# A change to a kernel

A Trainium2 kernel in raw Bass. Each change is traced through the code before it is run; then its result is given, and at the end why.

## The inputs

From the reference program:

~~~python
D_MODEL = 1024
BATCH = 1
SEQ = 512
DEPTH = 2
N_MIXERS = 2
PLE_DIM = 256
ATT_HEADS = 16
ATT_HEAD_DIM = 64
ATT_WIDTH = ATT_HEADS * ATT_HEAD_DIM
QUERY_BLOCK = 128
REC_HEADS = 8
REC_KEY_DIM = 128
REC_VAL_DIM = 128
REC_WIDTH = REC_HEADS * REC_KEY_DIM
REC_VWIDTH = REC_HEADS * REC_VAL_DIM
CHUNK = 64
N_ATT_LAYERS = (DEPTH + 1) // 2
N_REC_LAYERS = DEPTH // 2
EPS = 1e-6
DEPTH_2 = 1
HEAD_DIM = 64
N_HEADS_A = 8
N_HEADS_B = 8
WIDTH_A = N_HEADS_A * HEAD_DIM
WIDTH_B = N_HEADS_B * HEAD_DIM
ROPE_DIM = HEAD_DIM // 4
ROPE_THETA = 500000.0
IDX_HEADS = 8
IDX_DIM = 64
TOPK_MAX = 256
BLOCK_Q = 128
D_FF = 4 * D_MODEL
IN_SPLITS = (WIDTH_A, WIDTH_A, WIDTH_A,
             WIDTH_B, WIDTH_B, WIDTH_B,
             IDX_HEADS * IDX_DIM, IDX_DIM,
             IDX_HEADS,
             D_MODEL, D_MODEL)
IN_COLS = sum(IN_SPLITS)
_drawn_inputs = setup_inputs
def setup_inputs(seed=0):
    out = dict(first_inputs(seed))
    for name, value in second_inputs(seed + 1).items():
        if name != "x":
            out[name + "_2"] = value
    return out
def setup_inputs(seed=0):
    import zlib
    import numpy as np
    out = dict(_drawn_inputs(seed))
    spreads = {}
    factors = {'b_ada_2': 4.807, 'g_post_mix_2': 3.677, 'g_pre_ffn_2': 3.712, 'g_post_ffn_2': 3.82}
    for name, (base, spread) in spreads.items():
        noise = np.random.default_rng([zlib.crc32(name.encode()), seed]).standard_normal(out[name].shape)
        drawn = base * np.exp(spread * noise) if base else spread * noise
        out[name] = __import__('jax').numpy.asarray(drawn.astype(out[name].dtype))
    for name, factor in factors.items():
        out[name] = (out[name] * factor).astype(out[name].dtype)
    return out
~~~

## The kernel

This version passes the check below. Parts that the changes do not touch are left out, as marked.

~~~python
from contextlib import ExitStack
import numpy as np
import concourse.bass as bass
from concourse import mybir
P = 128
T = 512
TT = T // P
D = 1024
KT = D // P
G = 512
HD = 64
NEG = -3.0e38
EPS = 1e-6
TOPK = min(256, T // 4)
# ... lines 15 to 20 stand in the diff
KOFF = [0, 128, 384, 768]
SPREAD = {4: [(), (0, 1, 2), (3, 4, 5), (6, 7)], 2: [(0, 1, 2), (3, 4, 5, 6, 7)]}
F32 = mybir.dt.float32
F32R = mybir.dt.float32r
I32 = mybir.dt.int32
ALU = mybir.AluOpType
ACT = mybir.ActivationFunctionType
AX = mybir.AxisListType
TV = "DDDDADDADDAA"
TV_T, TV_V = (0, 2, 5, 8), (4, 7, 10, 11)
MID = "AAAADDDDAAAADDDD"
MID_T = (4, 6, 12, 14)
def out_stages(l, extra):
    return [(f"outa{l}", "DDDD", 2, 0, 0), (f"pt{l}", "DD", 0, 0, 0), *extra, (f"outb{l}", "DDDD", 2, 0, 0),
            (f"mid{l}", MID, 2, 0, 0), (f"pg{l}", "A" * 8, 4, 8, 0)]
STAGES = [
    ("tv0", "AAAA", 2, 0, 0), ("v0", "AAAA", 2, 0, 0), ("fl0", "A", 0, 0, 0), ("q0", "A" * 8, 4, 0, 0), ("ka0", "AAAA", 2, 0, 0),
    ("ada_r", "A", 0, 0, 0), ("kb0", "AAAA", 2, 0, 0), ("ada_c", "A", 0, 0, 0), ("g0", "", 4, 0, 0),
    *out_stages(0, []),
    ("tv1", TV, 2, 0, 0), ("v1", "AAAA", 2, 0, 0), ("fq1", "A" * 16, 8, 8, 0), ("ada_l", "D", 0, 0, 0), ("g1", "", 4, 0, 0),
    *out_stages(1, [("modt", "A", 0, 0, 0)]),
    ("tv2", TV, 2, 0, 0), ("qi2", "AAAAAAADDDAA", 2, 4, 0), ("vb2", "AAAAAAA" * 4, 2, 0, 0), ("qka2", "A" * 16, 4, 8, 0),
    ("b2", "A" * 8, 4, 0, 0), ("ga2", "", 4, 0, 0), ("gb2", "", 4, 0, 0), ("merge2", "A" * 16, 4, 16, 8),
    ("outa2", "DDDD", 2, 0, 0), ("outb2", "DDDD", 2, 0, 0), ("norm3", "D" * 8 + "AAAA", 2, 4, 4),
    ("ffn", "AAAADDDDDDDD" * 7 + "D" * 8, 30, 28, 28),
]
BASE, WHO, _at = {}, "", [0, 0, 0, 0]
for _name, _who, *_use in STAGES:
    BASE[_name] = tuple(_at)
    WHO += _who
    _at = [a + b for a, b in zip(_at, [len(_who), *_use])]
CHUNKS = _at[1]
SLOTS = 3
def stk(i, e, u):
    return 6 * i + 2 * (2 - u) + e + 1
class Chain:
    def __init__(self, eng, sem):
        self.eng, self.sem, self.n = eng, sem, 0
    def mark(self, ins):
        self.n += 1
        ins.then_inc(self.sem, 1)
    def wait(self):
        self.eng.wait_ge(self.sem, self.n)
    def after(self, ins):
        self.mark(ins)
        self.wait()
def build(nc, a):
    ctx = ExitStack()
    with ctx:
        def sb(name, shape, dt=F32):
            return ctx.enter_context(nc.sbuf_tensor(name, shape, dt))
        def sem(name):
            return ctx.enter_context(nc.semaphore(name))
        h = sb("h", [P, TT, D])
        slots_at = nc.sbuf_base
        slots = sb("slots", [P, 4 * 4096])
        at = {x: slots_at + 4 * 4096 * j for j, x in enumerate("ABCD")}
        slot = {x: slots[:, 4096 * j:4096 * j + 4096] for j, x in enumerate("ABCD")}
        feat = {x: slot[x][:, :].rearrange("p (k t) -> p k t", k=KT) for x in "ABCD"}
# ... lines 80 to 85 left out
        wk = nc.alloc_sbuf_tensor_at("work_hi", [P, KT, T], F32, offset=y_at)
        wl = nc.alloc_sbuf_tensor_at("work_lo", [P, KT, T], F32, offset=yl_at)
        raw, wh, wlo = [], [], []
        for s in range(SLOTS):
            raw_at = nc.sbuf_base
            raw.append(sb(f"w_raw{s}", [P, 4, G]))
            wlo.append(nc.alloc_sbuf_tensor_at(f"w_lo{s}", [P, 4, G], F32R, offset=raw_at))
            wh.append(sb(f"w_hi{s}", [P, 4, G], F32R))
        beside_h = [x[:, :, :].rearrange("p a (b c) -> p (a b) c", b=2) for x in wh]
        beside_l = [x[:, :, :].rearrange("p a (b c) -> p (a b) c", b=2) for x in wlo]
        beside_r = [x[:, :, :].rearrange("p a (b c) -> p (a b) c", b=2) for x in raw]
        ev_at = nc.sbuf_base
        ev = sb("ev", [P, 4, T])
        grow_at = nc.sbuf_base
        grow = sb("gain_row", [P, D])
        mask_at = nc.sbuf_base
        mask = sb("causal_mask", [P, T])
        stick = nc.alloc_sbuf_tensor_at("stick_sums", [P, 2 * P], F32R, offset=grow_at)
        grow_r = nc.alloc_sbuf_tensor_at("stick_hi0", [P, G], F32R, offset=grow_at + 4 * G)
        ev_r = nc.alloc_sbuf_tensor_at("stick_hi1", [P, 2, T], F32R, offset=ev_at + 8 * T)
        mask_r = nc.alloc_sbuf_tensor_at("stick_hi2", [P, T], F32R, offset=mask_at)
        stick_lo = nc.alloc_sbuf_tensor_at("stick_lo", [P, 6, T], F32R, offset=at["A"])
        ident = sb("ident", [P, P])
        small = sb("small_columns", [P, P + KT])
        gain0 = small[:, P:P + KT]
        modc, c_col = small[:, 0:48], small[:, 48:56]
        g_mix, g_post_mix, g_ffn, g_post_ffn = (small[:, 56 + 8 * j:64 + 8 * j] for j in range(4))
        lb_in = small[:, 88:104].rearrange("p (l k) -> p l k", l=2)
        ocol, bfc, sel, eps = small[:, 104:105], small[:, 105:106], small[:, 106:122], small[:, 122:123]
        mods = nc.dram_tensor("mod_rows", (6, D), F32)
        lbc = sb("lb_cols", [P, 6, KT])
        stat = sb("stat", [P, 64])
        stat2 = sb("stat2", [P, 32])
        sel_neg = sb("head_select_neg", [P, 16], F32R)
        m8 = sb("max8", [P, 8])
        one_in_32 = sb("one_in_32", [P, 34])
        perm = slot["D"][:, 3072:3200]
        rope = [slot["D"][:, 2048:2560], slot["D"][:, 2560:3072]]
        dup, perm_dup = slot["D"][:, 3200:3328], slot["D"][:, 3328:3456]
        wki = slot["B"][:, 2 * D:3 * D].rearrange("p (k n) -> p k n", k=KT)
        wki_h = nc.alloc_sbuf_tensor_at("w_ki_hi", [P, KT, P], F32R, offset=at["B"] + 12288)
        wki_l = nc.alloc_sbuf_tensor_at("w_ki_lo", [P, KT, P], F32R, offset=at["B"] + 8192)
        ki_raw = feat["A"][:, 7, :]
        idx_r = [feat["B"][:, j, :] for j in range(4)]
        x_cols = feat["D"]
        ada_w = [wk[:, 0:4, :], wk[:, 4:8, :], wl[:, 0:4, :]]
        ada_acc = [wl[:, j, :] for j in range(4, 8)] + [ev[:, j, :] for j in range(4)] + [wl[:, j, :] for j in range(4, 8)]
        ada_rows = ada_acc[0]
        msum = ev[:, 0, 0:48]
        tok_p = slot["C"][:, 0:1024].rearrange("p (t d) -> p t d", t=TT)
        junk = [slot["C"][:, 2048 + D * j:3072 + D * j] for j in range(2)]
        mod_rows = slot["C"][0:48, 1024:1152]
        p_h = nc.alloc_sbuf_tensor_at("p_hi", [P, 2, T], F32R, offset=at["D"])
        p_l = nc.alloc_sbuf_tensor_at("p_lo", [P, 2, T], F32R, offset=at["D"] + 4096)
        g_row, s_row = slot["B"][:, 0:D], slot["B"][:, D:2 * D]
        g_row3, s_row3 = slot["A"][:, 0:D], slot["A"][:, D:2 * D]
        wfl = slot["B"][:, 3 * D:4 * D].rearrange("p (k n) -> p k n", k=KT)
        wfl_h = nc.alloc_sbuf_tensor_at("w_fl_hi", [P, KT, P], F32R, offset=at["B"] + 4096)
        wfl_l = nc.alloc_sbuf_tensor_at("w_fl_lo", [P, KT, P], F32R, offset=at["B"] + 8192)
        tri, ones = stick[:, 0:P], stick[:, P:2 * P]
        strict, strict_neg = grow[:, 2 * P:3 * P], grow[:, 3 * P:4 * P]
        stk_sp = [[feat["A"][:, 3 * e + u, :] for u in range(3)] for e in range(2)]
        stk_at = [[feat["A"][:, 6, :], feat["A"][:, 7, :], slot["C"][:, 0:G]],
                  [slot["C"][:, j * D:j * D + G] for j in (1, 2, 3)]]
        stk_hi = [[ev_r[:, 0, :], ev_r[:, 1, :], mask_r[:, :]], [grow_r[:, :], yh[:, 7, :], yl[:, 7, :]]]
        stk_lo = [[stick_lo[:, 3 * e + u, :] for u in range(3)] for e in range(2)]
        isc = slot["A"][:, 2048:3328]
        level = ev[:, 0, 0:192].rearrange("p (l s) -> p l s", l=6).bitcast(I32)
        r_sc = [wk[:, 4 + e, :] for e in range(2)]
        def gate1(tile):
            return wk[:, 6 + tile, :] if tile < 2 else feat["A"][:, tile - 2, :]
        r_f2 = wk[:, 0:4, :].rearrange("p a (b c) -> p (a b) c", b=2)
        r_tree = wl[:, 0:4, :].rearrange("p a (b c) -> p (a b) c", b=2)
        r_kt = [wl[:, 4 + e, 0:384] for e in range(2)]
        r_st = [[wl[:, 4 + e, 384:512]] + [wl[:, 6, (2 * e + j) * P:(2 * e + j + 1) * P] for j in range(2)] for e in range(2)]
        r_junk = wl[:, 7, 0:2 * P]
        r_near = [wl[:, 7, (2 + e) * P:(3 + e) * P] for e in range(2)]
        bias_k = nc.alloc_sbuf_tensor_at("bias_k", [P, T], F32R, offset=at["D"] + 2048 * 4)
        fox_s = [[ev[:, e, :], ev[:, 2 + e, :], feat["D"][:, 5 + e, :]] for e in range(2)]
        fox_p = [[feat["D"][:, 2 * j + e, :] for j in range(2)] for e in range(2)]
        top_s = [[ev[:, e, :], ev[:, 2 + e, :], wl[:, 4 + e, :]] for e in range(2)]
        top_p = [[wk[:, 4 + 2 * j + e, :] for j in range(2)] for e in range(2)]
        nmax, esum, rsum = stat[:, 16:24], stat[:, 48:56], stat[:, 56:64]
        ps = ctx.enter_context(nc.psum_tensor("banks", [P, 8, 512], F32))
        w_landed = [sem(f"w_landed{s}") for s in range(SLOTS)]
        w_split, w_ready, w_free = sem("w_split"), sem("w_ready"), sem("w_free")
        bank_full, free = sem("bank_full"), {"A": sem("free_act"), "D": sem("free_dve")}
        ev_free, hi_done = sem("ev_free"), sem("hi_done")
        const_in, late_in = sem("const_in"), sem("late_in")
        dve_self, act_self = sem("dve_self"), sem("act_self")
        stored = sem("stored")
        S = {}
        def sg(name):
            if name not in S:
                S[name] = sem(name)
            return S[name]
        def emptied(n):
            return free[WHO[n]], WHO[:n + 1].count(WHO[n])
        def cols(w, c0, n=G, k0=0, kn=4):
            return w[k0 * P:(k0 + kn) * P, c0:c0 + n].rearrange("(k p) n -> p k n", p=P)
        win0, wout0 = a["att_w_in"][0], a["att_w_out"][0]
        win1, wout1 = a["rec_w_in"][0], a["rec_w_out"][0]
        win2, wout2 = a["w_in_2"][0], a["w_out_2"][0]
        wada = a["w_ada_2"][0]
        wff1, wff2 = a["w_ff1_2"][0], a["w_ff2_2"][0]
        def rows_of_chunk(c):
            return 2 if c in [BASE[f"mid{l}"][1] + n for l in range(2) for n in range(2)] else 4
        ctx.enter_context(nc.allow_non_contiguous_dma(reason="small columns of gains"))
        block = ctx.enter_context(nc.Block())
        @block.sync
        def _(sp):
            count = [0]
            def slot_of():
                c = count[0]
                if c >= SLOTS:
                    sp.wait_ge(w_free, c - SLOTS + 1)
                count[0] += 1
                return c % SLOTS
            def load(src, kn=4):
                s = slot_of()
                sp.dma_start(raw[s][:, 0:kn, :], src).then_inc(w_landed[s], 16)
            def load_groups(w, n, c0=0):
# ... lines 208 to 222 left out
            first = [2 * D, 2 * D + G, 0, G, D, D + G]
            for j in range(4):
# ... lines 225 to 227 left out
                sp.dma_start(raw[s][:, 2 * (j % 2):2 * (j % 2) + 2, :], cols(win0, first[0], k0=2 * j, kn=2))\
# ... lines 229 to 231 left out
            for adas in (0, 0, 3, 0, 0, 4, 3, 3, 3, 0):
# ... lines 233 to 235 left out
                load(cols(win0, first[count[0] // 2], k0=4 * (count[0] % 2)))
# ... lines 237 to 275 left out
        @block.gpsimd
# ... lines 277 to 288 left out
        @block.tensor
        def _(pe):
# ... lines 291 to 394 left out
            def attention(x, pairs, bias, side, probs, turned, q_of, k_of, v_of):
                steps, per = 4 * pairs, pairs // 2
                for t in range(steps + 3):
                    if t < steps:
                        i, q = divmod(t, 4)
# ... lines 400 to 422 left out
                    if t >= 3:
                        b = t - 3
                        i, q = divmod(b, 4)
# ... lines 426 to 547 left out
            for i in range(4):
                q_, k_ = [feat["A"][:, 2 * i + e, :] for e in range(2)], [feat["C"][:, 2 * i + e, :] for e in range(2)]
                for s in range(8):
                    for e in range(2):
# ... lines 552 to 565 left out
                        for unit in [u] if u < 8 else [] if u == 8 else [u - 1] if u < 15 else []:
                            beside("g1", 2 * i + unit // 8, unit % 8)
# ... lines 568 to 578 left out
                for unit in (14, 15):
                    beside("g1", 2 * i + unit // 8, unit % 8)
# ... lines 581 to 606 left out
            def rope_group(n, c):
                group(n, c, True)
                for m in range(4):
                    permuted(n + 4 + m, n + m, perm, ev[:, m, :])
# ... lines 611 to 620 left out
            permuted(n + 5, n, perm, ev[:, 0, :])
            permuted(n + 6, n + 1, perm, ev[:, 1, :])
# ... lines 623 to 628 left out
            permuted(n + 10, n + 2, perm, ev[:, 2, :])
            permuted(n + 11, n + 3, perm, ev[:, 3, :])
            n, c, _, _ = BASE["vb2"]
            for m in range(TT):
                wait_bank(n)
                for ch in range(2):
                    if m == 0:
                        pe.wait_ge(w_ready, c + (ch - 1))
                    for k in range(4):
                        mm = three(bank(n), (c + ch) % SLOTS, k, xh, xl, 4 * ch + k, m, False, ch == 0 and k == 0, ch == 1 and k == 3)
                    if ch == 0 and m == TT - 1:
                        mm.then_inc(w_free, 1)
                mm.then_inc(bank_full, 1)
                if m == TT - 1:
                    pe.drain().then_inc(w_free, 1)
                pe.wait_ge(sg("ki_ready"), 1)
                pe.wait_ge(ev_free, BASE["qi2"][2] + 5 + m)
                for q in range(1, TT):
                    kw = (q + 1) * P
                    for e in range(2):
                        wait_bank(n + 2 * q + e - 1)
                    for e in range(2):
                        hs = slice(HD * e, HD * e + HD)
                        pe.matmul(bank(n + 2 * q + e - 1)[:, 0:kw], feat["A"][hs, m, q * P:q * P + P], ki_raw[hs, 0:kw],
                                  start=True, stop=True).then_inc(bank_full, 1)
                n += 7
            n0, c0, u0, _ = BASE["qka2"]
            for g in range(2):
                rope_group(n0 + 8 * g, c0 + 2 * g)
            n0, c0, _, _ = BASE["b2"]
            for g in range(2):
                group(n0 + 4 * g, c0 + 2 * g, True)
            all_banks_free("merge2")
            attention("top", 4, False, "ga2", top_s, top_p, lambda i: feat["B"][:, i, :], lambda i: feat["B"][:, 4 + i, :],
                      lambda j, hd: tok["C"][:, j, HD * hd:HD * hd + HD])
            def unit_bank(e, j, t0):
                u, o = STK_UNIT[j]
                return ps[:, 3 * e + u, o + (t0 - j) * P:o + (TT - j) * P]
            def stick_scores(i, j, stop):
                qs, ks = feat["D"][:, i, :], feat["D"][:, 4 + i, :]
                for e in range(2):
                    hs = slice(HD * e, HD * e + HD)
                    mm = pe.matmul(unit_bank(e, j, j), ks[hs, j * P:j * P + P], qs[hs, j * P:T], start=True, stop=stop)
                    if stop and j < 3:
                        mm.then_inc(sg("stk_z"), 1)
            def stick_first(i, u):
                if i > 0:
                    pe.wait_ge(sg("stk_att"), stk(i - 1, 1, u))
                for j in [j for j in reversed(range(TT)) if STK_UNIT[j][0] == u]:
                    stick_scores(i, j, True)
            def stick_sums(i, j):
                pe.wait_ge(sg("stk_sp"), stk(i, 1, STK_UNIT[j][0]))
                stick_scores(i, j, False)
                for e in range(2):
                    for j2 in range(j, TT):
                        u, o = STK_UNIT[j2]
                        cut = slice(o, o + (TT - j2) * P)
                        pe.matmul(unit_bank(e, j, j2), tri if j2 == j else ones, stk_hi[e][u][:, cut], start=False, stop=False)
# ... lines 687 to 711 stand in the diff
                    for e in range(2):
                        hs, v0 = slice(HD * e, HD * e + HD), G + i * P + HD * e
                        u, o = STK_UNIT[j]
                        pe.wait_ge(sg("stk_att"), stk(i, e, u))
# ... lines 716 to 723 stand in the diff
            for g in range(4):
                group(n0 + 4 * g, c0 + g, True, act_h=yh, act_l=yl, a0=4 * (g % 2), chunks=1)
            groups("outa2", 1, False, ready=(sg("merged"), 0))
            group_by_halves(BASE["outb2"][0], BASE["outb2"][1], xh, xl)
            n0, c, _, _ = BASE["norm3"]
            for t in range(2):
                turn(n0 + 2 * t, t, tok["D"], (sg("norm3_xn"), t + 1))
            def half_of(half, m, ch):
                cut, s, w = slice(2 * half * P, 2 * half * P + 2 * P), (c + ch) % SLOTS, slice(m * P, m * P + P)
                out = bank(n0 + 8 + m)[:, cut]
                for k in range(4):
                    pe.matmul(out, wh[s][:, k, w], xh[:, 4 * ch + k, cut], start=ch == 0 and k == 0, stop=False)
                    pe.matmul(out, wh[s][:, k, w], xl[:, 4 * ch + k, cut], start=False, stop=False)
                    mm = pe.matmul(out, wlo[s][:, k, w], xh[:, 4 * ch + k, cut], start=False, stop=ch == 1 and k == 3)
                return mm
            pe.wait_ge(*emptied(n0 + 3))
            for ch in range(2):
                pe.wait_ge(w_ready, c + (ch - 1))
                for m in range(4):
                    half_of(0, m, ch)
                turn(n0 + 4 + 2 * ch, 2 + ch, tok["D"], (sg("norm3_xn"), ch + 3))
            pe.wait_ge(*emptied(n0 + 7))
            for m in range(4):
                half_of(1, m, 0)
                half_of(1, m, 1).then_inc(bank_full, 1)
            for ch in range(2):
                pe.drain().then_inc(w_free, 1)
            n, c, _, _ = BASE["ffn"]
            u0 = BASE["norm3"][2]
            for i in range(1, 9):
                if i < 8:
                    group(n, c, True)
                    n, c = n + 4, c + 2
                if i > 0:
                    pe.wait_ge(ev_free, u0 + 4 * i + 4)
                    for g in range(2):
                        group(n + 4 * g, c + g, False, act_h=yh, act_l=yl, a0=4 * ((i - 1) % 2), chunks=1)
                    n, c = n + 8, c + 2
        @block.scalar
        def _(act):
            A = Chain(act, act_self)
            highs = [0]
            def high(c):
                assert c == highs[0], (c, highs[0])
                highs[0] += 1
                s = c % SLOTS
                act.wait_ge(w_landed[s], 16 * (c // SLOTS + 1))
                kn = rows_of_chunk(c)
                act.activation(wh[s][:, 0:kn, :], raw[s][:, 0:kn, :], ACT.Copy).then_inc(w_split, 1)
            def high_after(name, d=0):
                high(BASE[name][1] + d + 2)
            def empty(n, dst, func=ACT.Copy, **kw):
                act.wait_ge(bank_full, n + 1)
                act.activation(dst, ps[:, n % 8, :], func, **kw).then_inc(free["A"], 1)
            def empty_to_ev(n, u, func=ACT.Copy, **kw):
                act.wait_ge(ev_free, u + 1)
                empty(n, ev[:, u % 4, :], func, **kw)
            squares = []
            def square(name, src, total, to=None):
# ... lines 783 to 787 left out
                squares.append((sg(name + "_squared"), 1 + sum(x[0] is sg(name + "_squared") for x in squares)))
# ... lines 789 to 823 left out
            def out_and_ple(l):
# ... lines 825 to 872 left out
                def square_of_half(m):
                    half, t = divmod(m, 4)
# ... lines 875 to 923 left out
                g, th = feat["A"][:, tile, :], feat["B"][:, tile, :]
# ... lines 925 to 991 left out
            act.dma_start(ev[:, 0, 0:192], a["c_levels"]).then_inc(sg("level_in"), 16)
# ... lines 993 to 1042 left out
            def rope_group(name, g, dst, scale):
                n, u = BASE[name][0] + 8 * g, BASE[name][2] + 4 * g
                high_after(name, 2 * g)
                for m in range(4):
                    empty_to_ev(n + m, u + m, scale=scale)
                high_after(name, 2 * g + 1)
                for m in range(4):
                    empty(n + 4 + m, dst(m))
            n, _, u, _ = BASE["qi2"]
            high_after("qi2", 0)
            for m in range(4):
                empty_to_ev(n + m, u + m)
            empty(n + 4, ki_raw)
            high_after("qi2", 1)
            for m, b in enumerate((5, 6, 10, 11)):
                empty(n + b, feat["A"][:, m, :])
            n = BASE["vb2"][0]
            for m in range(TT):
                empty(n + 7 * m, tok["C"][:, m, G:D])
                if m == 1:
                    high_after("vb2", 0)
                for j in range(6):
                    b = 6 * m + j
                    if b >= 4:
                        act.wait_ge(sg("idx_acc"), b - 3)
                    act.wait_ge(bank_full, n + 7 * m + j + 2)
                    kw = (j // 2 + 2) * P
                    act.activation(idx_r[b % 4][:, 0:kw], ps[:, (n + 7 * m + j + 1) % 8, 0:kw], ACT.Relu).then_inc(free["A"], 1)
            high_after("vb2", 1)
            act.wait_ge(sg("idx_acc"), 24)
            rope_group("qka2", 0, lambda m: feat["B"][:, m, :], HD ** -0.5)
            rope_group("qka2", 1, lambda m: feat["B"][:, 4 + m, :], 1.0)
            empty_groups("b2", 1, lambda m: feat["D"][:, m, :], scale=HD ** -0.5)
            act.wait_ge(ev_free, BASE["qka2"][2] + 12)
            empty_groups("b2", 1, lambda m: feat["D"][:, 4 + m, :], skip=4)
            act.dma_start(grow[:, 0:512], a["c_stick"]).then_inc(sg("tri_in"), 16)
            act.sem_inc(sg("ga2_free"), 1)
            attention("top", 4, "ga2", top_s, top_p, lambda tile: beside(
                "ga2", tile, feat["A"][:, tile, :] if tile < 2 else feat["B"][:, GATE_A[tile], :]))
            for k in range(KT):
                src = feat["A"][:, GATE_A.index(k), :] if GATE_A.index(k) < 2 else feat["B"][:, k, :]
                act.activation(feat["B"][:, k, :], src, ACT.Sigmoid).then_inc(sg("gates"), 1)
            act.wait_ge(sg("gates"), KT)
            act.preload_act_table_set("natural_log_exp_and_others")
            def stick_logs(i, u):
                w = STK_COLS[u]
                for e in range(2):
                    act.wait_ge(sg("stk_z"), stk(i, e, u))
                    act.activation(stk_sp[e][u][:, 0:w], ps[:, 3 * e + u, 0:w], ACT.Abs).then_inc(sg("stk_abs"), 1)
                for e in range(2):
                    act.wait_ge(sg("stk_abs"), stk(i, e, u))
                    act.activation(stk_sp[e][u][:, 0:w], stk_sp[e][u][:, 0:w], ACT.Exp, scale=-1.0).then_inc(sg("stk_exp"), 1)
                for e in range(2):
                    act.wait_ge(sg("stk_exp"), stk(i, e, u))
                    act.activation(stk_sp[e][u][:, 0:w], stk_sp[e][u][:, 0:w], ACT.Ln, bias=1.0).then_inc(sg("stk_ln"), 1)
            def stick_weights(i, u):
                w = STK_COLS[u]
# ... lines 1100 to 1112 stand in the diff
                for m in range(4):
                    if g % 2:
                        x = feat["D"][:, GATE_B[4 * (g // 2) + m], :]
                        act.activation(x, x, ACT.Sigmoid).then_inc(sg("gates"), 1)
                    empty_to_ev(n0 + 4 * g + m, u0 + 4 * g + m)
                high_after("merge2", g)
            act.wait_ge(sg("stk_out"), 4)
            act.dma_start(grow[:, :], mods.ap()[2].partition_broadcast(P)).then_inc(sg("gain_row_in"), 16)
            act.dma_start(g_row3, mods.ap()[4].partition_broadcast(P)).then_inc(sg("g_row3"), 16)
            act.dma_start(s_row3, mods.ap()[3].partition_broadcast(P)).then_inc(sg("s_row3"), 16)
            act.preload_act_table_set("sqrt_and_others")
            high_after("outa2", 0)
            for m in range(TT):
                square_of_bank("outa2", BASE["outa2"][0] + m, stat[:, m:m + 1])
                if m == 1:
                    high_after("outa2", 1)
            add_eps("outa2", stat[:, 0:4])
            high_after("outb2", 0)
            def square_of_row(t):
                act.wait_ge(sg("post2"), t + 1)
                square("norm3", h[:, t, :], stat[:, 8 + t:9 + t])
                root("norm3", stat[:, 32 + t:33 + t], stat[:, 8 + t:9 + t], eps)
            n0 = BASE["norm3"][0]
            act.wait_ge(sg("outa2_eps"), 1)
            for half in range(2):
                for m in (2 * half, 2 * half + 1):
                    square_of_bank("outb2", BASE["outb2"][0] + m, stat[:, 4 + m:5 + m])
                    root("outb2", stat[:, 12 + m:13 + m], stat[:, 4 + m:5 + m], stat[:, m:m + 1])
                if half == 0:
                    square_of_row(0)
                    square_of_row(1)
            turned("norm3", n0, 0)
            turned("norm3", n0 + 2, 1)
            high_after("outb2", 1)
            square_of_row(2)
            square_of_row(3)
            turned("norm3", n0 + 4, 2)
            turned("norm3", n0 + 6, 3)
            act.wait_ge(sg("post2"), TT)
            act.dma_start(grow[:, :], mods.ap()[5].partition_broadcast(P)).then_inc(sg("gain_row_in"), 16)
            n, c, u, _ = BASE["norm3"]
            high(c + 2)
            for m in range(4):
                empty_to_ev(n + 8 + m, u + m, ACT.Relu)
            high(c + 3)
            n, c, u, _ = BASE["ffn"]
            for i in range(1, 9):
                if i < 8:
                    high(c + 2)
                    for m in range(4):
                        empty_to_ev(n + m, u + m, ACT.Relu)
                    high(c + 3)
                    n, c, u = n + 4, c + 2, u + 4
                if 0 < i < 8:
                    high(c + 2)
                    high(c + 3)
                    n, c = n + 8, c + 2
            for m in range(8):
                half, t = divmod(m, 4)
# ... lines 1172 to 1179 left out
        @block.vector
        def _(dve):
# ... lines 1182 to 1232 left out
            def out_and_ple(l):
# ... lines 1234 to 1237 left out
                    dve.tensor_tensor(p_l[:, k, :], ps[:, (n + k) % 8, :], p_h[:, k, :].bitcast(F32), ALU.subtract).then_inc(free["D"], 1)
# ... lines 1239 to 1245 left out
                def add_gated(m):
                    half, t = divmod(m, 4)
                    dve.wait_ge(*emptied(n0 + m))
                    e = ev[:, (u0 + m) % 4, :]
                    hh = h[:, t, half * G:half * G + G]
                    V.after(dve.tensor_tensor(e, e, tok["A"][:, t, half * G:half * G + G], ALU.mult))
# ... lines 1252 to 1321 left out
            def modulation(first, last):
                for n in range(first, last):
# ... lines 1324 to 1337 left out
            def modulation_columns(first, last, sums):
                V.after(dve.tensor_tensor(modc[:, first:last], modc[:, first:last], sums, ALU.add))
# ... lines 1340 to 1409 left out
            for m in range(8):
                dve.wait_ge(*emptied(n0 + m))
                e = ev[:, (u0 + m) % 4, :]
# ... lines 1413 to 1428 left out
            dve.sem_inc(free["D"], 1)
# ... lines 1430 to 1500 left out
            def rope_tile(n, u, dst):
                dve.wait_ge(*emptied(n))
                e = ev[:, u % 4, :]
# ... lines 1504 to 1514 left out
            dve.sem_inc(free["D"], 3)
# ... lines 1516 to 1521 left out
                    strip = isc[:, KOFF[q]:KOFF[q] + kw]
                    dve.wait_ge(*emptied(BASE["vb2"][0] + 7 * m + j + 1))
                    V.after(dve.scalar_tensor_tensor(out=strip, in0=idx_r[b % 4][:, 0:kw],
                                                     scalar=stat2[:, 8 * q + hh:8 * q + hh + 1],
                                                     in1=mask[:, 384 - q * P:512] if hh == 0 else strip,
                                                     op0=ALU.mult, op1=ALU.add))
                    dve.sem_inc(sg("idx_acc"), 1)
            for m, b in enumerate((5, 6, 10, 11)):
                rope_tile(n + b, u + m, feat["A"][:, m, :])
                if m > 0:
                    index_sums(m - 1)
            index_sums(3)
            tw, eq = slot["A"][:, 0:512], slot["A"][:, 512:1024]
            def choose(q):
                kw = (q + 1) * P
                strip, w, e = isc[:, KOFF[q]:KOFF[q] + kw], tw[:, 0:kw], eq[:, 0:kw]
                V.after(dve.tensor_copy(w, strip))
                for r in range(TOPK // 8):
                    V.after(dve.max(m8[:, :], w))
                    if r < TOPK // 8 - 1:
                        V.after(dve.match_replace(w, m8[:, :], w, NEG))
                V.after(dve.tensor_scalar(e, strip, m8[:, 7:8], None, ALU.is_equal))
                V.after(dve.tensor_scalar(w, strip, m8[:, 7:8], None, ALU.is_gt))
                V.after(dve.tensor_reduce(stat[:, 24:25], w, AX.X, ALU.add))
                V.after(dve.tensor_scalar(stat[:, 25:26], stat[:, 24:25], -1.0, float(TOPK), ALU.mult, ALU.add))
                V.after(dve.tensor_tensor_scan(strip, e, e, 0.0, ALU.add, ALU.bypass))
                V.after(dve.scalar_tensor_tensor(out=e, in0=strip, scalar=stat[:, 25:26], in1=e, op0=ALU.is_le, op1=ALU.mult))
                V.after(dve.tensor_tensor(w, w, e, ALU.add))
                V.after(dve.tensor_scalar(strip, w, 1.0, -NEG, ALU.subtract, ALU.mult))
            V.after(dve.tensor_copy(isc[:, 0:P], mask[:, 384:512]))
            choose(1)
            n, _, u, _ = BASE["qka2"]
            for m in range(4):
                rope_tile(n + 4 + m, u + m, feat["B"][:, m, :])
            choose(2)
            for m in range(4):
                rope_tile(n + 12 + m, u + 4 + m, feat["B"][:, 4 + m, :])
            choose(3)
            dve.wait_ge(*emptied(BASE["merge2"][0] - 1))
            dve.wait_ge(sg("tri_in"), 16)
            V.after(dve.tensor_copy(stick[:, :], grow[:, 0:2 * P]))
            dve.sem_inc(sg("tri_ready"), 1)
            attention("top", 4, lambda q: isc[:, KOFF[q]:KOFF[q] + (q + 1) * P], top_s, output_of_top)
            dve.sem_inc(sg("gb2_free"), 1)
            def diagonals(x, u):
                return x[:, 0:384].rearrange("p (a c) -> p a c", c=P)[:, 0:3:2, :] if u == 2 else x[:, 0:P].unsqueeze(1)
            def each(mask_, u):
                return mask_.unsqueeze(1).broadcast_to([P, 2 if u == 2 else 1, P])
            def stick_masks(i, u):
                for e in range(2):
                    dve.wait_ge(sg("stk_r"), stk(i, e, u))
                    x = diagonals(ps[:, 3 * e + u, :], u)
                    dve.tensor_tensor(x, x, each(strict_neg, u), ALU.add).then_inc(sg("stk_arg"), 1)
            def stick_split(i, e, u):
                w = STK_COLS[u]
                x, hi, lo = stk_sp[e][u][:, 0:w], stk_hi[e][u][:, 0:w], stk_lo[e][u][:, 0:w]
                dve.wait_ge(sg("stk_ln"), stk(i, e, u))
                V.after(dve.scalar_tensor_tensor(out=x, in0=ps[:, 3 * e + u, 0:w], scalar=0.0, in1=x, op0=ALU.max, op1=ALU.add))
# ... lines 1580 to 1604 stand in the diff
                    k = 4 * (g // 2) + m
                    dve.wait_ge(*emptied(n0 + 4 * g + m))
                    dve.wait_ge(sg("gates"), KT + (k + 1 if g % 2 else 4 * (g // 2)))
                    e, ya = ev[:, (u0 + 4 * g + m) % 4, :], feat["B"][:, GATE_A[k], :]
                    if g % 2 == 0:
                        V.after(dve.tensor_tensor(ya, e, ya, ALU.mult))
                    else:
                        V.after(dve.tensor_tensor(e, e, feat["D"][:, GATE_B[k], :], ALU.mult))
                        V.after(dve.tensor_tensor(e, ya, e, ALU.add))
                        split_tile(e, s0 + k, X, k).then_inc(sg("merged"), 1)
                        dve.wait_ge(sg("merged"), k + 1)
                    dve.sem_inc(ev_free, 1)
            first_half(2)
            n = BASE["norm3"][0]
            second_half(2, 0)
            second_half(2, 1)
            dve.wait_ge(sg("g_row3"), 16)
            dve.wait_ge(sg("s_row3"), 16)
            whole_rows("norm3", 0, g_row3, s_row3)
            whole_rows("norm3", 1, g_row3, s_row3)
            second_half(2, 2)
            gain_of_second_half(2, 3)
            lows("norm3", n, 0)
            lows("norm3", n + 2, 1)
            new_rows(2, 3)
            whole_rows("norm3", 2, g_row3, s_row3)
            whole_rows("norm3", 3, g_row3, s_row3)
            lows("norm3", n + 4, 2)
            lows("norm3", n + 6, 3)
            def squared_relu(n, u, s, i):
                for m in range(4):
                    dve.wait_ge(*emptied(n + m))
                    e = ev[:, (u + m) % 4, :]
                    V.after(dve.tensor_tensor(e, e, e, ALU.mult))
                    split_tile(e, s + m, Y, 4 * (i % 2) + m).then_inc(ev_free, 1)
            squared_relu(n + 8, BASE["norm3"][2], BASE["norm3"][3], 0)
            n, _, u, s = BASE["ffn"]
            for i in range(1, 9):
                if i < 8:
                    squared_relu(n, u, s, i)
                    n, u, s = n + 4, u + 4, s + 4
                if i > 0:
                    for m in range(8 if i < 8 else 4):
                        y = tok["B"][:, m % 4, (m // 4) * G:(m // 4) * G + G]
                        dve.wait_ge(bank_full, n + m + 1)
                        if i == 1:
                            dve.tensor_copy(y, ps[:, (n + m) % 8, :]).then_inc(free["D"], 1)
                        else:
                            dve.wait_ge(*emptied(n + m - (12 if i < 8 else 8)))
                            dve.tensor_tensor(y, y, ps[:, (n + m) % 8, :], ALU.add).then_inc(free["D"], 1)
                    n += 8
            n -= 8
            dve.wait_ge(sg("gain_row_in"), 64)
            for t in range(TT):
                dve.wait_ge(*emptied(n + t))
                V.after(dve.tensor_tensor(tok["D"][:, t, 0:G], tok["B"][:, t, 0:G], grow[:, 0:G], ALU.mult))
            for t in range(TT):
                m = 4 + t
                y = tok["B"][:, t, G:D]
                dve.wait_ge(bank_full, n + m + 1)
                dve.tensor_tensor(y, y, ps[:, (n + m) % 8, :], ALU.add).then_inc(free["D"], 1)
                dve.wait_ge(*emptied(n + m))
                V.mark(dve.tensor_tensor(tok["D"][:, t, G:D], y, grow[:, G:D], ALU.mult))
                dve.wait_ge(sg("post3_root"), t + 1)
                V.after(dve.reciprocal(stat[:, 12 + t:13 + t], stat[:, 12 + t:13 + t]))
                dve.scalar_tensor_tensor(out=h[:, t, :], in0=tok["D"][:, t, :], scalar=stat[:, 12 + t:13 + t], in1=h[:, t, :],
                                         op0=ALU.mult, op1=ALU.add).then_inc(sg("final"), 1)
# ... lines 1672 to 1731 left out
~~~

## The check

Each version is built for the chip and then run in the instruction-level simulator with its race detector on. The run must end, and the outputs must be finite and agree with the reference within bounds. A version can fail by a data race, a semaphore race, a deadlock, NaN or inf, wrong values, a read of memory that it has not written, or a refusal by the build. The simulator fills memory that was never written with NaN and refuses most reads of bytes that still belong to an earlier tile.

## Change 1, to the kernel above

~~~diff
--- before.py
+++ after.py
@@ -15,6 +15,7 @@
 ISCALE = (64 ** -0.5) * (8 ** -0.5)
 STK_UNIT = [(0, 0), (1, 0), (2, 0), (2, 256)]
 STK_COLS = [512, 384, 384]
+STK_DENSE = [(6, 2, 0, 1, 4, 3), (0, 3, 3, 2, 4, 4), (0, 3, 3, 2, 4, 4), (0, 3, 3, 2, 4, 4)]
 GATE_A = [3, 7, 0, 4, 1, 5, 2, 6]
 GATE_B = [3, 7, 0, 4, 1, 5, 2, 6]
 TREE = {4: 0, 8: 128, 16: 192, 32: 224, 64: 240, 128: 248}
@@ -687,25 +688,11 @@
                         mm = pe.matmul(unit_bank(e, j, j2), tri if j2 == j else ones, stk_lo[e][u][:, cut], start=False, stop=j2 == TT - 1)
                     if j < 3:
                         mm.then_inc(sg("stk_r"), 1)
-            def stick_beside(i, units):
-                for unit in units:
+            def stick_beside(i, block):
+                first = sum(STK_DENSE[i][:block])
+                for unit in range(first, first + STK_DENSE[i][block]):
                     beside("gb2", 2 * i + unit // 8, unit % 8)
-            pe.wait_ge(sg("tri_ready"), 1)
-            for u in (2, 1, 0):
-                stick_first(0, u)
-            for i in range(4):
-                stick_beside(i, range(0, 10))
-                stick_sums(i, 3)
-                stick_sums(i, 2)
-                stick_beside(i, range(10, 11))
-                stick_sums(i, 1)
-                stick_beside(i, range(11, 12))
-                stick_sums(i, 0)
-                stick_beside(i, range(12, 14))
-                if i < 3:
-                    stick_first(i + 1, 2)
-                    stick_first(i + 1, 1)
-                stick_beside(i, range(14, 16))
+            def stick_output(i):
                 if i > 0:
                     pe.wait_ge(sg("stk_out"), i)
                 for j in range(TT):
@@ -716,8 +703,27 @@
                         mm = pe.matmul(ps[hs, 6, j * P:T], tok["C"][:, j, v0:v0 + HD], stk_at[e][u][:, o:o + (TT - j) * P],
                                        start=j == 0, stop=j == TT - 1)
                 mm.then_inc(sg("stk_o"), 1)
+            pe.wait_ge(sg("tri_ready"), 1)
+            for u in (2, 1, 0):
+                stick_first(0, u)
+            for i in range(4):
+                stick_beside(i, 0)
+                stick_sums(i, 3)
+                stick_sums(i, 2)
+                stick_beside(i, 1)
+                stick_sums(i, 1)
+                stick_beside(i, 2)
+                if i < 3:
+                    stick_first(i + 1, 2)
+                stick_beside(i, 3)
+                stick_sums(i, 0)
+                if i < 3:
+                    stick_first(i + 1, 1)
+                stick_beside(i, 4)
+                stick_output(i)
                 if i < 3:
                     stick_first(i + 1, 0)
+                stick_beside(i, 5)
             pe.wait_ge(sg("stk_out"), 4)
             pe.wait_ge(sg("gb2_free"), 9)
             n0, c0, _, _ = BASE["merge2"]
@@ -1100,13 +1106,19 @@
                 for e in range(2):
                     act.wait_ge(sg("stk_arg"), stk(i, e, u))
                     act.activation(stk_at[e][u][:, 0:w], ps[:, 3 * e + u, 0:w], ACT.Exp).then_inc(sg("stk_att"), 1)
+            for u in (2, 1, 0):
+                stick_logs(0, u)
             for i in range(4):
-                stick_logs(i, 2)
-                stick_logs(i, 1)
-                stick_logs(i, 0)
-                for u in (2, 1, 0):
-                    stick_weights(i, u)
+                stick_weights(i, 2)
+                stick_weights(i, 1)
+                if i < 3:
+                    stick_logs(i + 1, 2)
+                stick_weights(i, 0)
+                if i < 3:
+                    stick_logs(i + 1, 1)
                 high_after("gb2", i)
+                if i < 3:
+                    stick_logs(i + 1, 0)
             act.wait_ge(sg("gb2_moved"), 2)
             n0, _, u0, _ = BASE["merge2"]
             for g in range(4):
@@ -1580,25 +1592,34 @@
                 V.after(dve.tensor_tensor(diagonals(x, u), diagonals(x, u), each(strict, u), ALU.mult))
                 V.after(dve.tensor_copy(hi, x))
                 dve.tensor_tensor(lo, x, hi.bitcast(F32), ALU.subtract).then_inc(sg("stk_sp"), 1)
+            def gate_moved(tile):
+                i, second = divmod(tile, 2)
+                dve.wait_ge(sg("gb2_full"), tile + 1)
+                dve.tensor_copy(ev[:, second, :] if i == 0 else feat["D"][:, i - 1 + 4 * second, :], ps[:, 7, :]).then_inc(sg("gb2_free"), 1)
+            for u in (2, 1):
+                for e in range(2):
+                    stick_split(0, e, u)
             for i in range(4):
-                stick_split(i, 0, 2)
-                dve.wait_ge(sg("gb2_full"), 2 * i + 1)
-                dve.tensor_copy(ev[:, 0, :] if i == 0 else feat["D"][:, i - 1, :], ps[:, 7, :]).then_inc(sg("gb2_free"), 1)
-                stick_split(i, 1, 2)
-                for u in (1, 0):
-                    for e in range(2):
-                        stick_split(i, e, u)
-                    stick_masks(i, u + 1)
+                stick_split(i, 0, 0)
+                gate_moved(2 * i - 1 if i else 0)
+                stick_masks(i, 2)
+                stick_split(i, 1, 0)
+                stick_masks(i, 1)
+                if i > 0:
+                    gate_moved(2 * i)
                 stick_masks(i, 0)
-                dve.wait_ge(sg("gb2_full"), 2 * i + 2)
-                dve.tensor_copy(ev[:, 1, :] if i == 0 else feat["D"][:, i + 3, :], ps[:, 7, :]).then_inc(sg("gb2_free"), 1)
-                if i == 3:
+                if i < 3:
+                    for u in (2, 1):
+                        for e in range(2):
+                            stick_split(i + 1, e, u)
+                else:
                     for j in range(2):
                         dve.tensor_copy(feat["D"][:, 3 + 4 * j, :], ev[:, j, :]).then_inc(sg("gb2_moved"), 1)
                 dve.wait_ge(sg("stk_o"), i + 1)
                 V.after(dve.tensor_copy(yh[:, i + 4, :], ps[:, 6, :]))
                 dve.tensor_tensor(yl[:, i + 4, :], ps[:, 6, :], yh[:, i + 4, :].bitcast(F32), ALU.subtract)\
                    .then_inc(sg("stk_out"), 1)
+            gate_moved(7)
             n0, _, u0, s0 = BASE["merge2"]
             for g in range(4):
                 for m in range(4):
~~~

### Trace

1. The hunks in order.
- The constant `STK_DENSE` is new: per head i, six counts of gate units.
- PE: `stick_beside` takes a block number. The output matmuls move into `stick_output`. In the loop, `stick_first(i + 1, 2)` moves ahead of `stick_sums(i, 0)`. Semaphores stk_z, stk_r, stk_att, stk_out, stk_o; banks 3e+u, 6, 7.
- ACT: `stick_logs(i + 1, u)` is interleaved with `stick_weights(i, u)`. Touches stk_sp, stk_at, stk_abs/exp/ln/att.
- DVE: `gate_moved(tile)` replaces the inline copies. Splits of the next head follow `stick_masks(i, 0)`. Touches stk_sp, stk_hi, stk_lo, ev 0/1, slot D, gb2_free, stk_out.

2. Do the unit counts still cover the gates? Row 0 is 6+2+0+1+4+3 = 16. Rows 1 to 3 are 0+3+3+2+4+4 = 16. Each i runs units 0..15 of tiles 2i and 2i+1 once, in ascending order, as `first = sum(STK_DENSE[i][:block])` gives.

3. Do the semaphore ordinals hold? `stk(i,e,u)` = 6i+2(2-u)+e+1, so each semaphore must rise in the order u = 2, 1, 0 and e = 0, 1 within it.
- stk_z: first(0,2), (0,1), (0,0), then (1,2), (1,1), (1,0): values 1..6, then 7..12. In order.
- stk_r: j=2, 1, 0 give 2 each, order kept.
- stk_sp: splits (0,·,2), (0,·,1), (0,0,0), (0,1,0), then (1,·,2). Order kept.
- stk_arg: masks 2, 1, 0. ACT's stk_abs, stk_exp and stk_ln run in logs order (0,·), (1,2), (1,1), (1,0), and stk_att in weights order. All agree, and each has a single incrementing engine.

4. Is there a deadlock at i = 0? PE runs 6 units, then sums 3 and 2 wait for stk_sp 2, given by DVE's opening splits. Two more units complete tile 0. sums(0,1) waits stk_sp 4, also already on DVE's path. DVE takes split(0,0,0), then `gate_moved(0)` needs gb2_full 1, which eight units supply. masks(0,2) waits stk_r 2. first(1,2) waits stk_att 2, from weights(0,2). sums(0,0) waits stk_sp 6, from split(0,1,0), which comes after masks(0,2) only. There is no cycle. The bodies of `beside` are left out, so the bank 7 wait is not visible.

5. Middle trip, i = 1: `gate_moved(1)` needs tile 1, completed in block 5 of i = 0. `gate_moved(2)` needs units 0..7 of i = 1: 0+3+3+2 = 8 are issued before sums(1,0). masks(1,0) follows and needs stk_r 12. The order fits. Last trip, i = 3: `gate_moved(7)` comes after the final output, and its units sit in block 5 ahead of PE's `wait_ge(sg("gb2_free"), 9)`: 1+8 = 9. It closes.

6. Do the gate copies overwrite live q or k? `gate_moved(2i)` writes D[i-1], the q of head i-1. `gate_moved(2i-1)` writes D[i+2], the k of head i-2. Both heads have finished their scores, since masks of head i-1 have all completed. ev[0] and ev[1] are separate from `ev_r`, which starts at offset 8·T, i.e. ev tiles 2 and 3. No conflict.

7. Output hazards: weights(i+1,2) overwrites stk_at, which `stick_output(i)` reads. The weights wait stk_arg of i+1, given by masks(i+1,2), and DVE reaches those only after `dve.wait_ge(sg("stk_o"), i + 1)`. Bank 6 is guarded by `pe.wait_ge(sg("stk_out"), i)`. Both are ordered.

8. PSUM: first(i+1,2) overwrites banks 2 and 5 after `pe.wait_ge(sg("stk_att"), stk(i - 1, 1, u))`, i.e. 6i+2 for the old head, so ACT's Exp reads are complete. sums(i,0) writes only banks 0 and 3, since `unit_bank(e, j, j2)` takes the unit from j = 0. Banks are clean.

9. What does sums(i,0) read in SBUF? For j2 = 0..3 it takes `stk_hi[e][u]` and `stk_lo[e][u]` with u = 0, 1, 2, 2. So for j2 = 2 it reads unit 2 columns 0:256, and for j2 = 3 columns 256:384. When may these bytes be rewritten? For hi, the next writer is split(i+1,e,2) on DVE, issued after masks(i,0) has waited stk_r 6i+6, signalled by the last matmuls of sums(i,0). That closes for hi.

10. For lo, the addresses matter. `stick_lo` is `[P, 6, T]` F32R at `offset=at["A"]`, and `stk_lo[e][u]` is `stick_lo[:, 3 * e + u, :]`. `stk_sp[e][u]` is `feat["A"][:, 3*e+u, :]`, with slot A starting at at["A"] and rows of 512 fp32. Both begin at at["A"] + 2048(3e+u): the same bytes. For e=0, u=2 that is +4096, for e=1, u=2 it is +10240.

11. Who else writes them? `stick_logs(i + 1, 2)` on ACT runs Abs into `stk_sp[e][2][:, 0:384]`, then Exp and Ln in place. Its wait is stk_z ≥ stk(i+1,e,2): for i=0, 7 and 8. Those come from first(1,2), issued on PE before block 3 and before sums(0,0). ACT's preceding instructions are weights(0,2) and weights(0,1), which wait stk_arg 4. That implies masks(0,1), stk_r 4 and sums(0,1) finished, and says nothing of sums(0,0).

12. Could some other edge order sums(0,0) before that Abs? stk_r 5 and 6 are consumed by masks(0,0), whose stk_arg 5 and 6 are awaited in weights(0,0), now after logs(1,2) on ACT. In the reverse direction, sums(0,0) waits only stk_sp 6, which DVE gives without needing logs(1,2). So ACT writing |z| of head 1 and PE reading the low parts of head 0 are unordered both ways. The old order issued first(i+1,2) after sums(i,0), so the same stk_z wait covered the reads.

13. Is unit 1 exposed too? first(i+1,1) is issued after sums(i,0), and matmuls complete in program order, so stk_z there covers the reads of unit 1. Only unit 2 is hit, for i = 0, 1, 2.

14. Weighing: semaphore order, deadlock, banks and outputs hold on the printed lines. The one fault is the SBUF overlap of `stk_lo[e][2]` with ACT's Abs output, for which no wait exists on any schedule. Wrong values could follow, but the race detector should meet the unordered pair first. The forecast is a data race.

Verdict before the run: it fails with a data race (chance of passing: 3 in 100).

### Result

The version failed with a data race.

~~~text
RaceCondition: Single-core race (core 0)
WRITE(slots) without proper synchronization with prior op READ(stick_lo_58) which is PE instruction #5240, but this WRITE is only synchronized with PE instructions through #5228.
Prior Instruction I-7140 :  PE Matmult out=[dt.float32@banks_set+256:[[4096, 128], [1, 256]]] in=[dt.float32r@stick_lo_58_set+1024:[[3072, 128], [1, 256]], dt.float32r@stick_sums_54_set+128:[[256, 128], [1, 128]]] start_tensor_calc=False stop_tensor_calc=False tile_size=(128, 128) tile_position=(0, 0) 
Current Instruction I-11449 : ACT Activation wait:S[stk_z]>=7 out=[dt.float32@slots_set+1024:[[16384, 128], [1, 384]]] in=[dt.float32@banks_set+1024:[[4096, 128], [1, 384]], 0, 1, 0] func=ActivationFunctionType.Abs  update:S[stk_abs]++1
~~~

## Trying a fix

Steps 10 to 12 already found this: `stick_lo_58` at +1024 is `stk_lo[0][2]`, read for j2 = 2 by the PE matmul into `banks` +256 in `stick_sums(0, 0)`, and `slots` +1024 is `stk_sp[0][2]`, which ACT's Abs overwrites after `stk_z` >= 7. The early `stick_first(i + 1, 2)` must follow `stick_sums(i, 0)`.

~~~diff
--- before.py
+++ after.py
@@ -714,9 +714,8 @@
                 stick_sums(i, 1)
                 stick_beside(i, 2)
-                if i < 3:
-                    stick_first(i + 1, 2)
                 stick_beside(i, 3)
                 stick_sums(i, 0)
                 if i < 3:
+                    stick_first(i + 1, 2)
                     stick_first(i + 1, 1)
                 stick_beside(i, 4)
~~~

The `stk_z` wait of every Abs on unit 2 now covers the reads in `stick_sums(i, 0)`, for both e and all three transitions. ACT waits longer before `stick_weights(i, 0)`, but the sums need only `stk_sp` 6i+6, whose logs precede that point, so no cycle arises. Unit counts and semaphore ordinals stay the same. The left-out body of `beside` and the later moved gate copies are the remaining risk, and a small one. Chance of passing: 91 in 100.

The patched version passed the check.

The run confirms that, with unit 2's scores after `stick_sums(i, 0)`, the simulator finds no fault; it was not run on a chip. The patch cures the fault and gives up part of the change: those scores no longer run ahead of these sums. Moving `stick_logs(i + 1, 2)` behind `stick_weights(i, 0)` on ACT, whose `stk_arg` wait implies the sums, is another place; no run tested it. The try's sentence that the early `stick_first(i + 1, 2)` "must follow" `stick_sums(i, 0)` is therefore too strong: the scores write only banks 2 and 5, and it is ACT's Abs that must come after the reads.

## Why change 1 failed

The rule that decides the case is that engines run unsynchronised, so each cross-engine reuse of bytes needs a semaphore path. It comes from the Trainium skill, whose overview of the architecture calls unsynchronised access to the same memory a real hazard.

Before the change two things protected these lines: PE issued the next head's unit 2 scores after `stick_sums(i, 0)`, and ACT ran the next head's logs after `stick_weights(i, 0)`. The change removed both, so a chip could feed PE values of the next head as low parts; this was not run.

The trace in hindsight. The forecast was right, and steps 10 to 12 decided it.

Step 4 is false in one detail: split(0,1,0) "comes after masks(0,2) only". DVE issues `stick_split(i, 0, 0)`, `gate_moved(2 * i - 1 if i else 0)` and `stick_masks(i, 2)` before it, so gb2_full 1 is also on its path. PE issues those eight units (6+2) earlier, so no cycle follows. Step 5 is false in one detail too: the eight units of tile 7 do not all sit in block 5. By `STK_DENSE[3]`, block 4 holds four of them and block 5 the other four. Both blocks come before PE's wait for `gb2_free` 9, so its conclusion stands.

Step 4 also leaves the bank 7 wait open, since the body of `beside` is left out. The pass of the patched version settles the deadlock and semaphore doubts in the simulator for its own order, with the unit 2 scores behind `stick_sums(i, 0)`. It does not test the earlier place of those scores, for which steps 4 and 8 argue from the code.

To carry over. When software pipelining moves the next iteration's producer ahead of the current one's last consumer, check every buffer that shares bytes with an operand of that consumer, under the same name or another. For each one, ask whether some wait ahead of the new write still implies the last read.
